# Scratch-tile placement in the expert overflow path, order of the differential-attention heads, and depth of the weight prefetch

A Trainium2 kernel in Tile, reviewed for correctness before it was run.

## The reference

~~~python
import math
import jax, jax.numpy as jnp
from jax import lax
import numpy as np
D_MODEL = 1024
BATCH = 1
SEQ = 256
DEPTH = 2
PLE_DIM = 256
BLOCK_Q = 128
DIFF_HEADS = 4
DIFF_DK = 64
DIFF_DV = 2 * DIFF_DK
RET_HEADS = 4
RET_DK = 64
RET_DV = 128
RET_CHUNK = 128
FOX_HEADS = 16
FOX_DH = D_MODEL // FOX_HEADS
REL_BUCKETS = 32
REL_MAX_DIST = 128
N_GROUPS = 4
EXPERTS_PER_GROUP = 4
N_EXPERTS = N_GROUPS * EXPERTS_PER_GROUP
TOP_K = 2
D_FF_EXPERT = D_MODEL // 2
DEEPNORM_ALPHA = (2 * DEPTH) ** 0.25
DEEPNORM_BETA = (8 * DEPTH) ** -0.25
LN_EPS = 1e-5
ROPE_BASE = 10000.0
A_QK = DIFF_HEADS * 2 * DIFF_DK
A_V = DIFF_HEADS * DIFF_DV
B_QK = RET_HEADS * RET_DK
B_V = RET_HEADS * RET_DV
EVEN_IN = 2 * A_QK + A_V + 2 * B_QK + 2 * B_V
EVEN_OUT = A_V + B_V
ODD_IN = 3 * FOX_HEADS * FOX_DH + FOX_HEADS
kernel_name = "hybrid_diffattn_retnet_fox_groupmoe"
def layer_norm(x, g, b):
    xf = x.astype(jnp.float32)
    mu = jnp.mean(xf, -1, keepdims=True)
    var = jnp.mean(jnp.square(xf - mu), -1, keepdims=True)
    return ((xf - mu) * lax.rsqrt(var + LN_EPS) * g.astype(jnp.float32) + b.astype(jnp.float32)).astype(x.dtype)
def head_rms_norm(y, g):
    yf = y.astype(jnp.float32)
    yf = yf * lax.rsqrt(jnp.mean(jnp.square(yf), -1, keepdims=True) + LN_EPS)
    return (yf * g.astype(jnp.float32)).astype(y.dtype)
def head_layer_norm(y, g):
    yf = y.astype(jnp.float32)
    mu = jnp.mean(yf, -1, keepdims=True)
    var = jnp.mean(jnp.square(yf - mu), -1, keepdims=True)
    return ((yf - mu) * lax.rsqrt(var + LN_EPS) * g.astype(jnp.float32)).astype(y.dtype)
def to_heads(t, n_heads):
    b, s, _ = t.shape
    return t.reshape(b, s, n_heads, -1).transpose(0, 2, 1, 3)
def merge_heads(t):
    b, h, s, d = t.shape
    return t.transpose(0, 2, 1, 3).reshape(b, s, h * d)
def rotary(x, pos):
    half = x.shape[-1] // 2
    inv = ROPE_BASE ** (-jnp.arange(half, dtype=jnp.float32) / half)
    ang = pos.astype(jnp.float32)[:, None] * inv[None, :]
    cos, sin = jnp.cos(ang), jnp.sin(ang)
    x1, x2 = x[..., :half], x[..., half:]
    return jnp.concatenate([x1 * cos - x2 * sin, x2 * cos + x1 * sin], -1).astype(x.dtype)
def t5_bucket(dist):
    max_exact = REL_BUCKETS // 2
    d = jnp.maximum(dist, 1).astype(jnp.float32)
    large = max_exact + (jnp.log(d / max_exact) / math.log(REL_MAX_DIST / max_exact)
                         * (REL_BUCKETS - max_exact)).astype(jnp.int32)
    large = jnp.minimum(large, REL_BUCKETS - 1)
    return jnp.where(dist < max_exact, dist, large)
def sweep_query_blocks(fn, seq):
    out = lax.map(fn, jnp.arange(seq // BLOCK_Q) * BLOCK_Q)
    n, b, h, q, d = out.shape
    return out.transpose(1, 2, 0, 3, 4).reshape(b, h, n * q, d)
def diff_attention(q1, q2, k1, k2, v, rel_bias, lam):
    seq = q1.shape[2]
    key_pos = jnp.arange(seq)
    scale = DIFF_DK ** -0.5
    def block(start):
        q_pos = start + jnp.arange(BLOCK_Q)
        dist = q_pos[:, None] - key_pos[None, :]
        causal = dist >= 0
        bias = jnp.moveaxis(rel_bias[t5_bucket(jnp.maximum(dist, 0))], -1, 0).astype(jnp.float32)
        def probs(q, k):
            qb = lax.dynamic_slice_in_dim(q, start, BLOCK_Q, axis=2)
            s = jnp.einsum('bhqd,bhkd->bhqk', qb, k).astype(jnp.float32) * scale + bias
            return jax.nn.softmax(jnp.where(causal, s, -jnp.inf), axis=-1)
        a = probs(q1, k1) - lam * probs(q2, k2)
        return jnp.einsum('bhqk,bhkd->bhqd', a.astype(v.dtype), v)
    return sweep_query_blocks(block, seq)
def retention(q, k, v):
    b, h, s, dk = q.shape
    dv = v.shape[-1]
    c = RET_CHUNK
    n = s // c
    log_g = jnp.log1p(-jnp.exp2(-5.0 - jnp.arange(h, dtype=jnp.float32)))
    j = jnp.arange(c, dtype=jnp.float32)
    rel = j[:, None] - j[None, :]
    decay_in = jnp.where(rel >= 0, jnp.exp(jnp.maximum(rel, 0.0)[None] * log_g[:, None, None]), 0.0)
    q_decay = jnp.exp((j + 1.0)[None] * log_g[:, None])
    k_decay = jnp.exp((c - 1.0 - j)[None] * log_g[:, None])
    chunk_decay = jnp.exp(c * log_g)
    qc = q.reshape(b, h, n, c, dk)
    kc = k.reshape(b, h, n, c, dk)
    vc = v.reshape(b, h, n, c, dv)
    scores = jnp.einsum('bhncd,bhnmd->bhncm', qc, kc) * decay_in[None, :, None]
    inner = jnp.einsum('bhncm,bhnme->bhnce', scores, vc)
    kv = jnp.einsum('bhnmd,bhnme->bhnde', kc * k_decay[None, :, None, :, None], vc)
    def step(state, kv_i):
        return chunk_decay[None, :, None, None] * state + kv_i, state
    init = jnp.zeros((b, h, dk, dv), kv.dtype)
    _, state_prev = lax.scan(step, init, jnp.moveaxis(kv, 2, 0))
    state_prev = jnp.moveaxis(state_prev, 0, 2)
    cross = jnp.einsum('bhncd,bhnde->bhnce', qc * q_decay[None, :, None, :, None], state_prev)
    return (inner + cross).reshape(b, h, s, dv).astype(v.dtype)
def forgetting_attention(q, k, v, log_f):
    seq = q.shape[2]
    key_pos = jnp.arange(seq)
    scale = FOX_DH ** -0.5
    cum = jnp.cumsum(log_f.astype(jnp.float32), axis=-1)
    def block(start):
        q_pos = start + jnp.arange(BLOCK_Q)
        causal = q_pos[:, None] >= key_pos[None, :]
        qb = lax.dynamic_slice_in_dim(q, start, BLOCK_Q, axis=2)
        cq = lax.dynamic_slice_in_dim(cum, start, BLOCK_Q, axis=2)
        s = (jnp.einsum('bhqd,bhkd->bhqk', qb, k).astype(jnp.float32) * scale
             + cq[..., :, None] - cum[..., None, :])
        pr = jax.nn.softmax(jnp.where(causal, s, -jnp.inf), axis=-1)
        return jnp.einsum('bhqk,bhkd->bhqd', pr.astype(v.dtype), v)
    return sweep_query_blocks(block, seq)
def even_mixer(x, w_in, w_out, lam_params, diff_g, ret_g, rel_bias, layer_idx):
    b, s, _ = x.shape
    u = x @ w_in
    cuts = np.cumsum([A_QK, A_QK, A_V, B_QK, B_QK, B_V])
    qa, ka, va, qb, kb, vb, gb = jnp.split(u, cuts, axis=-1)
    qa = qa.reshape(b, s, DIFF_HEADS, 2, DIFF_DK).transpose(0, 2, 3, 1, 4)
    ka = ka.reshape(b, s, DIFF_HEADS, 2, DIFF_DK).transpose(0, 2, 3, 1, 4)
    va = to_heads(va, DIFF_HEADS)
    lam_init = 0.8 - 0.6 * math.exp(-0.3 * layer_idx)
    lp = lam_params.astype(jnp.float32)
    lam = jnp.exp(jnp.sum(lp[0] * lp[1])) - jnp.exp(jnp.sum(lp[2] * lp[3])) + lam_init
    ya = diff_attention(qa[:, :, 0], qa[:, :, 1], ka[:, :, 0], ka[:, :, 1], va, rel_bias, lam)
    ya = head_rms_norm(ya, diff_g) * (1.0 - lam_init)
    pos = jnp.arange(s)
    qr = rotary(to_heads(qb, RET_HEADS), pos)
    kr = rotary(to_heads(kb, RET_HEADS), pos) * (RET_DK ** -0.5)
    yb = head_layer_norm(retention(qr, kr, to_heads(vb, RET_HEADS)), ret_g)
    yb = jax.nn.silu(gb) * merge_heads(yb)
    y = jnp.concatenate([merge_heads(ya).astype(x.dtype), yb.astype(x.dtype)], axis=-1)
    return y @ w_out
def odd_mixer(x, w_in, b_forget, w_out):
    u = x @ w_in
    width = FOX_HEADS * FOX_DH
    q, k, v, f_logit = jnp.split(u, [width, 2 * width, 3 * width], axis=-1)
    log_f = jax.nn.log_sigmoid((f_logit + b_forget).astype(jnp.float32)).transpose(0, 2, 1)
    y = forgetting_attention(to_heads(q, FOX_HEADS), to_heads(k, FOX_HEADS), to_heads(v, FOX_HEADS), log_f)
    return merge_heads(y) @ w_out
def grouped_moe(h, router_w, w_gate, w_up, w_down):
    b, s, _ = h.shape
    probs = jax.nn.softmax(jnp.einsum('bsd,de->bse', h, router_w).astype(jnp.float32), axis=-1)
    grp = probs.reshape(b, s, N_GROUPS, EXPERTS_PER_GROUP)
    grp_score = jnp.sum(lax.top_k(grp, TOP_K)[0], axis=-1)
    best = jnp.argmax(grp_score, axis=-1)
    in_group = jnp.repeat(jax.nn.one_hot(best, N_GROUPS, dtype=jnp.bool_), EXPERTS_PER_GROUP, axis=-1)
    vals, idx = lax.top_k(jnp.where(in_group, probs, -1.0), TOP_K)
    gates = vals / jnp.sum(vals, -1, keepdims=True)
    dense_gate = jnp.sum(jax.nn.one_hot(idx, N_EXPERTS, dtype=jnp.float32) * gates[..., None], axis=-2)
    dense_gate = dense_gate.astype(h.dtype)
    y = jnp.zeros_like(h)
    for e in range(N_EXPERTS):
        a = jax.nn.silu(h @ w_gate[e]) * (h @ w_up[e])
        y = y + dense_gate[..., e:e + 1] * (a @ w_down[e])
    return y
def setup_inputs(seed: int = 0) -> dict:
    key = jax.random.key(seed)
    ks = jax.random.split(key, 24)
    f32 = jnp.float32
    n_even = (DEPTH + 1) // 2
    n_odd = DEPTH // 2
    beta = DEEPNORM_BETA
    def nrm(k, shape, scale):
        return jax.random.normal(k, shape, f32) * scale
    even_cols = np.concatenate([np.ones(2 * A_QK), np.full(A_V, beta), np.ones(2 * B_QK),
                                np.full(B_V, beta), np.ones(B_V)]).astype(np.float32)
    odd_cols = np.concatenate([np.ones(2 * FOX_HEADS * FOX_DH), np.full(FOX_HEADS * FOX_DH, beta),
                               np.full(FOX_HEADS, 0.5)]).astype(np.float32)
    return {
        "x": nrm(ks[0], (BATCH, SEQ, D_MODEL), 1.0),
        "p": nrm(ks[1], (DEPTH, BATCH, SEQ, PLE_DIM), 1.0),
        "rel_bias": nrm(ks[2], (REL_BUCKETS, DIFF_HEADS), 0.5),
        "router_w": nrm(ks[3], (D_MODEL, N_EXPERTS), D_MODEL ** -0.5),
        "even_w_in": nrm(ks[4], (n_even, D_MODEL, EVEN_IN), D_MODEL ** -0.5) * jnp.asarray(even_cols),
        "even_w_out": nrm(ks[5], (n_even, EVEN_OUT, D_MODEL), beta * EVEN_OUT ** -0.5),
        "even_lambda": nrm(ks[6], (n_even, 4, DIFF_DK), 0.1),
        "even_diff_norm": 1.0 + nrm(ks[7], (n_even, DIFF_DV), 0.02),
        "even_ret_norm": 1.0 + nrm(ks[8], (n_even, RET_DV), 0.02),
        "odd_w_in": nrm(ks[9], (n_odd, D_MODEL, ODD_IN), D_MODEL ** -0.5) * jnp.asarray(odd_cols),
        "odd_b_forget": jax.random.uniform(ks[10], (n_odd, FOX_HEADS), f32, 1.0, 4.0),
        "odd_w_out": nrm(ks[11], (n_odd, FOX_HEADS * FOX_DH, D_MODEL), beta * D_MODEL ** -0.5),
        "ln_mix_g": 1.0 + nrm(ks[12], (DEPTH, D_MODEL), 0.02),
        "ln_mix_b": nrm(ks[13], (DEPTH, D_MODEL), 0.02),
        "ln_ffn_g": 1.0 + nrm(ks[14], (DEPTH, D_MODEL), 0.02),
        "ln_ffn_b": nrm(ks[15], (DEPTH, D_MODEL), 0.02),
        "moe_w_gate": nrm(ks[16], (DEPTH, N_EXPERTS, D_MODEL, D_FF_EXPERT), beta * D_MODEL ** -0.5),
        "moe_w_up": nrm(ks[17], (DEPTH, N_EXPERTS, D_MODEL, D_FF_EXPERT), beta * D_MODEL ** -0.5),
        "moe_w_down": nrm(ks[18], (DEPTH, N_EXPERTS, D_FF_EXPERT, D_MODEL), beta * D_FF_EXPERT ** -0.5),
        "ple_proj": nrm(ks[19], (DEPTH, PLE_DIM, D_MODEL), 0.5 * PLE_DIM ** -0.5),
        "ple_gate": nrm(ks[20], (DEPTH, D_MODEL, D_MODEL), D_MODEL ** -0.5),
    }
def reference(x, p, rel_bias, router_w, even_w_in, even_w_out, even_lambda, even_diff_norm,
              even_ret_norm, odd_w_in, odd_b_forget, odd_w_out, ln_mix_g, ln_mix_b,
              ln_ffn_g, ln_ffn_b, moe_w_gate, moe_w_up, moe_w_down, ple_proj, ple_gate):
    for i in range(DEPTH):
        j = i // 2
        if i % 2 == 0:
            mix = even_mixer(x, even_w_in[j], even_w_out[j], even_lambda[j], even_diff_norm[j],
                             even_ret_norm[j], rel_bias, i)
        else:
            mix = odd_mixer(x, odd_w_in[j], odd_b_forget[j], odd_w_out[j])
        h = layer_norm(DEEPNORM_ALPHA * x + mix.astype(x.dtype), ln_mix_g[i], ln_mix_b[i])
        ffn = grouped_moe(h, router_w, moe_w_gate[i], moe_w_up[i], moe_w_down[i])
        h = layer_norm(DEEPNORM_ALPHA * h + ffn, ln_ffn_g[i], ln_ffn_b[i])
        x = h + jax.nn.sigmoid(h @ ple_gate[i]) * (p[i] @ ple_proj[i])
    return x
_drawn_inputs = setup_inputs
def setup_inputs(seed=0):
    import zlib
    import numpy as np
    out = dict(_drawn_inputs(seed))
    spreads = {}
    factors = {}
    for name, (base, spread) in spreads.items():
        noise = np.random.default_rng([zlib.crc32(name.encode()), seed]).standard_normal(out[name].shape)
        drawn = base * np.exp(spread * noise) if base else spread * noise
        out[name] = __import__('jax').numpy.asarray(drawn.astype(out[name].dtype))
    for name, factor in factors.items():
        out[name] = (out[name] * factor).astype(out[name].dtype)
    return out
~~~

## The kernel before

This version deadlocked:

~~~text
DeadlockException: Deadlock detected!
Tile oaT_1850 (needed by I-1788, BassTileConditionalBlock from kernel.py::832) is waiting for a slot of tag 'aT' of pool 'mo0' (bufs=2); only 1 of that tag's slots is held (by aT_1649), but this control-flow block can't start until as many are free as its body uses.
Tile wt_4309 (needed by I-4310, InstDMACopy from kernel.py::153) is waiting for a slot of tag 'wt' (without tag= or offset=, a tile's tag is its name) of pool 'wp' (bufs=14); all of that tag's slots are held by wt_1754, wt_1756, wt_1758, wt_1760, wt_1762, wt_1764, wt_1766, wt_1768, wt_1770, wt_1772, wt_4268, wt_4270, wt_4305, wt_4307.
If the tiles on a line above must be live at the same time, raise bufs= for their tag or give some of them another tag.
  line 908, in kernel: with tile.TileContext(nc) as tc:
~~~

Parts that the change does not touch are left out, as marked.

~~~python
import math
from contextlib import ExitStack
import numpy as np
import concourse.bass as bass
import concourse.tile as tile
from concourse import mybir
from concourse._compat import with_exitstack
F32 = mybir.dt.float32
FR = mybir.dt.float32r
BF = mybir.dt.bfloat16
I32 = mybir.dt.int32
U32 = mybir.dt.uint32
AF = mybir.ActivationFunctionType
OP = mybir.AluOpType
AX = mybir.AxisListType
D = 1024
S = 256
FF = 512
NE = 16
CAP = 64
ALPHA = 4.0 ** 0.25
EPS = 1e-5
LAM_INIT = 0.8 - 0.6 * math.exp(-0.3 * 0)
NEG = -1e30
DEPTH = 2
# ... lines 26 to 51 left out
PLAN = plan()
AT = {k: i for i, k in enumerate(PLAN)}
NCHUNK = len(PLAN)
# ... lines 55 to 117 left out
P_MG, P_MB, P_FG, P_FB, P_DG, P_RG, P_RW, P_WF, P_END = 0, 16, 32, 48, 64, 65, 66, 194, 322
# ... lines 119 to 132 left out
def trunk(ctx: ExitStack, tc, w, xT_d, pT_d, prm_d, rows_d, rb_d, cst_d, e_d, dt_d, out):
    nc = tc.nc
    PE, ACT, DVE, POOL = nc.tensor, nc.scalar, nc.vector, nc.gpsimd
    const = ctx.enter_context(tc.tile_pool(name="const", bufs=1))
    big = ctx.enter_context(tc.tile_pool(name="big", bufs=1))
    wp = ctx.enter_context(tc.tile_pool(name="wp", bufs=NBUF))
    wsp = ctx.enter_context(tc.tile_pool(name="wsp", bufs=NSPL))
    small = ctx.enter_context(tc.tile_pool(name="small", bufs=2))
    psum = ctx.enter_context(tc.tile_pool(name="psum", bufs=4, space=bass.MemoryType.PSUM))
    dram = ctx.enter_context(tc.tile_pool(name="dram", bufs=1, space=bass.MemoryType.DRAM))
    def bank(tag, dt=F32):
        return psum.tile([128, 512], dt, name=tag, tag=tag)
    ahead = {}
    pos = [0]
    def fetch(n=1):
        for _ in range(n):
# ... lines 149 to 151 left out
            t = wp.tile([128, 2048], F32, name="wt", tag="wt")
# ... lines 153 to 159 left out
    cst = const.tile([128, C_END], F32, name="cst")
    prm = const.tile([128, P_END], F32, name="prm")
    def slot(i, name, dt=F32, shape=(128, 8, S)):
        return big.tile(list(shape), dt, name=name, tag=f"s{i}")
# ... lines 164 to 180 left out
    identr = const.tile([128, 128], FR, name="identr")
    DVE.tensor_copy(identr, ident)
    mhalf = const.tile([128, 8], F32, name="mhalf")
# ... lines 184 to 189 left out
    def wsplit(wt, j, n=512):
        src = wt.rearrange("p k n -> p (k n)")[:, j * 1024:(j + 1) * 1024]
        hi = wsp.tile([128, 1024], FR, name="whi", tag="whi")
        lo = wsp.tile([128, 1024], FR, name="wlo", tag="wlo")
# ... lines 194 to 215 left out
    def norm_stats(banks2, name):
        st = small.tile([128, 2, 6], F32, name=name + "st")
        for i in range(2):
            DVE.bn_stats(st[:, i, :], banks2[i])
        mv = small.tile([128, 2], F32, name=name + "mv")
        DVE.bn_aggr(mv, st)
        ve = small.tile([128, 1], F32, name=name + "ve")
        DVE.tensor_scalar(ve, mv[:, 1:2], EPS / ALPHA ** 2, None, op0=OP.add)
        rs = small.tile([128, 1], F32, name=name + "rs")
# ... lines 225 to 245 left out
    def even(x2, y2, acc):
        with ExitStack() as es:
            one = es.enter_context(tc.tile_pool(name="ev1", bufs=1))
            two = es.enter_context(tc.tile_pool(name="ev2", bufs=2))
# ... lines 250 to 253 left out
            rb = one.tile([33, 4], F32, name="rb")
            nc.scalar.dma_start(out=rb, in_=rb_d)
            em = tmp[0:33, 1280:1664]
            nc.scalar.dma_start(out=em, in_=e_d)
            dt = one.tile([128, 4, 256], F32, name="dt")
            nc.scalar.dma_start(out=dt.rearrange("p h t -> p (h t)"), in_=dt_d)
            lsum = one.tile([128, 2], F32, name="lsum")
            lscr = one.tile([128, 64], F32, name="lscr")
            for i in range(2):
                DVE.scalar_tensor_tensor(lscr, lam_p[:, 128 * i:128 * i + 64], 1.0,
                                         lam_p[:, 128 * i + 64:128 * i + 128], op0=OP.mult, op1=OP.mult,
                                         accum_out=lsum[:, i:i + 1])
            lexp = one.tile([128, 2], F32, name="lexp")
            ACT.activation(lexp, lsum, AF.Exp)
            nlam = one.tile([128, 1], F32, name="nlam")
            DVE.tensor_tensor(nlam, lexp[:, 1:2], lexp[:, 0:1], op=OP.subtract)
            DVE.tensor_scalar(nlam, nlam, LAM_INIT, None, op0=OP.subtract)
            qka = slot(4, "qka")
            qaT, kaT = qka[:, 0:4, :], qka[:, 4:8, :]
            for dst, c0 in ((qaT, 0), (kaT, 512)):
                wts = [take("ein", c0, kh) for kh in range(2)]
                bk = [bank("acc") for _ in range(2)]
                proj_T(bk, wts, x2, 4)
                for i in range(2):
                    ACT.activation(dst[:, 2 * i:2 * i + 2, :].rearrange("p b t -> p (b t)"), bk[i], AF.Copy,
                                   scale=0.125 if c0 == 0 else 1.0)
                if c0 == 0:
                    pb = bank("w")
                    PE.matmul(pb[0:4, 0:384], lhsT=rb, rhs=em, start=True, stop=True)
                    bt = tmp[0:4, 1664:2048]
                    DVE.tensor_copy(bt, pb[0:4, 0:384])
                    scr = dram.tile([4, 384], F32, name="scr")
                    nc.scalar.dma_start(out=scr, in_=bt)
                    sap = scr[:, :]
                    brev = tmp[:, 0:1024].rearrange("p (h k) -> p h k", h=4)
                    nc.scalar.dma_start(out=brev, in_=bass.AP(
                        tensor=sap.tensor, offset=sap.offset, ap=[[1, 128], [384, 4], [1, 256]]))
            bias = one.tile([128, 4, 384], F32, name="bias")
            for i in range(2):
                o = bank("w")
                PE.matmul(o, lhsT=cst[:, C_J:C_J + 128], rhs=brev[:, 2 * i:2 * i + 2, :].rearrange("p h k -> p (h k)"),
                          start=True, stop=True)
                o = o.rearrange("p (h k) -> p h k", h=2)
                DVE.tensor_copy(bias[:, 2 * i:2 * i + 2, 0:256], o)
                DVE.tensor_copy(bias[:, 2 * i:2 * i + 2, 256:384], o[:, :, 128:256])
            apT = {}
            def a_scores(h):
                t = two.tile([128, 2, 384], F32, name="t")
                for c in range(2):
                    s = bank("w")
                    r = slice(c * 64, c * 64 + 64)
                    PE.matmul(s[:, 0:256], lhsT=qaT[r, h, 128:256], rhs=kaT[r, h, :], start=True, stop=True)
                    PE.matmul(s[:, 256:384], lhsT=qaT[r, h, 0:128], rhs=kaT[r, h, 0:128], start=True, stop=True)
                    DVE.tensor_tensor(t[:, c, :], s[:, 0:384], bias[:, h, :], op=OP.add)
                nm = two.tile([128, 2, 2], F32, name="nm")
                DVE.tensor_reduce(nm[:, 1, :], t[:, :, 0:256], axis=AX.X, op=OP.max, negate=True)
                DVE.tensor_reduce(nm[:, 0, :], t[:, :, 256:384], axis=AX.X, op=OP.max, negate=True)
                rs = two.tile([128, 2, 2], F32, name="rs")
                for tt, c0, c1 in ((1, 0, 256), (0, 256, 384)):
                    for c in range(2):
                        ACT.activation(t[:, c, c0:c1], t[:, c, c0:c1], AF.Exp, bias=nm[:, tt, c:c + 1],
                                       accum_out=rs[:, tt, c:c + 1])
                ri = two.tile([128, 2, 2], F32, name="ri", bufs=4)
                DVE.reciprocal(ri, rs)
                co = two.tile([128, 2], F32, name="co")
                DVE.scalar_tensor_tensor(co, rs[:, :, 0], nlam, ri[:, :, 1], op0=OP.mult, op1=OP.mult)
                ap = t[:, 0, :]
                for tt, c0, c1 in ((1, 0, 256), (0, 256, 384)):
                    DVE.scalar_tensor_tensor(ap[:, c0:c1], t[:, 1, c0:c1], co[:, tt:tt + 1], t[:, 0, c0:c1],
                                             op0=OP.mult, op1=OP.add)
                pt = bank("w")
                PE.transpose(pt[:, 0:128], ap[:, 256:384], ident)
                PE.transpose(pt[:, 128:256], ap[:, 0:128], ident)
                PE.transpose(pt[:, 256:384], ap[:, 128:256], ident)
                aT = two.tile([128, 384], F32, name="aT", bufs=4)
                ACT.activation(aT, pt[:, 0:384], AF.Copy)
                apT[h] = (aT, ri)
            def tok(c0):
                wts = [take("ein", c0, kh) for kh in range(2)]
                bk = [bank("acc") for _ in range(2)]
                proj_tok(bk, wts, x2)
                return bk
            a_scores(0)
            qk = tok(1536)
            a_scores(1)
            rot = slot(3, "rot", shape=(128, 4, 512))
            for tt in range(2):
                q3 = qk[tt].rearrange("p (h d) -> p h d", d=64)
                ctb = cst[:, C_CT + 64 * tt:C_CT + 64 * tt + 64]
                stb = cst[:, C_ST + 64 * tt:C_ST + 64 * tt + 64]
                DVE.tensor_tensor(rot[:, tt, :].rearrange("p (h d) -> p h d", d=64), q3,
                                  ctb[:, None, :].to_broadcast([128, 8, 64]), op=OP.mult)
                sw = rot[:, 2 + tt, :].rearrange("p (h d) -> p h d", d=64)
                for i in range(2):
                    DVE.tensor_tensor(sw[:, :, 32 * i:32 * i + 32], q3[:, :, 32 - 32 * i:64 - 32 * i],
                                      stb[:, None, 32 * i:32 * i + 32].to_broadcast([128, 8, 32]), op=OP.mult)
                DVE.tensor_tensor(rot[:, tt, :], rot[:, tt, :], sw.rearrange("p h d -> p (h d)"), op=OP.add)
            va = tok(1024)
            va_sb = one.tile([128, 2, 512], F32, name="va_sb")
            for tt in range(2):
                ACT.activation(va_sb[:, tt, :], va[tt], AF.Copy)
            a_scores(2)
            qkT = one.tile([128, 4, 256], F32, name="qkT")
            for i in range(2):
                pt = bank("w").rearrange("p (b t) -> p b t", b=2)
                for b in range(2):
                    for tt in range(2):
                        c = (2 * i + b) * 128
                        PE.transpose(pt[:, b, tt * 128:(tt + 1) * 128], rot[:, tt, c:c + 128], ident)
                ACT.activation(qkT[:, 2 * i:2 * i + 2, :], pt, AF.Copy)
            vb = tok(2048)
            vg = slot(4, "vg", shape=(128, 4, 512))
            vb_sb, sg = vg[:, 0:2, :], vg[:, 2:4, :]
            for tt in range(2):
                ACT.activation(vb_sb[:, tt, :], vb[tt], AF.Copy)
            a_scores(3)
            sT = one.tile([128, 4, 384], F32, name="sT", tag="bias")
            for h in range(4):
                r = slice((h % 2) * 64, (h % 2) * 64 + 64)
                s = bank("w")
                PE.matmul(s[:, 0:256], lhsT=qkT[r, 2 + h // 2, 0:128], rhs=qkT[r, h // 2, :], start=True, stop=True)
                PE.matmul(s[:, 256:384], lhsT=qkT[r, 2 + h // 2, 128:256], rhs=qkT[r, h // 2, 128:256],
                          start=True, stop=True)
                DVE.tensor_tensor(sT[:, h, 0:256], s[:, 0:256], dt[:, h, :], op=OP.mult)
                DVE.tensor_tensor(sT[:, h, 256:384], s[:, 256:384], dt[:, h, 0:128], op=OP.mult)
            gb = tok(2560)
            for tt in range(2):
                ACT.activation(sg[:, tt, :], gb[tt], AF.Silu)
            def pv(src, v, tt, h, o):
                q = slice(h * 128, (h + 1) * 128)
                PE.matmul(o[:, q], lhsT=src[:, tt * 128:(tt + 1) * 128], rhs=v[:, 0, q], start=True, stop=tt == 0)
                if tt:
                    PE.matmul(o[:, q], lhsT=src[:, 256:384], rhs=v[:, 1, q], start=False, stop=True)
            yh, yl = slot(2, "yh", FR), slot(3, "yl", FR)
            y2.extend((yh, yl))
            gs = one.tile([128, 2], F32, name="gs")
            DVE.tensor_scalar(gs[:, 0:1], prm[:, P_DG:P_DG + 1], (1.0 - LAM_INIT) / ALPHA, None, op0=OP.mult)
            DVE.tensor_scalar(gs[:, 1:2], prm[:, P_RG:P_RG + 1], 1.0 / ALPHA, None, op0=OP.mult)
            def to_yT(src, k0, g, tt):
                pt = bank("w").rearrange("p (b t) -> p b t", b=4)
                for h in range(4):
                    PE.transpose(pt[:, h, :], src[:, h * 128:(h + 1) * 128], ident)
                c = slice(tt * 128, (tt + 1) * 128)
                ACT.activation(yh[:, k0:k0 + 4, c], pt, AF.Copy, scale=g)
                DVE.scalar_tensor_tensor(yl[:, k0:k0 + 4, c], pt, g, yh[:, k0:k0 + 4, c],
                                         op0=OP.mult, op1=OP.subtract)
            for tt in range(2):
                o = bank("w")
                for h in range(4):
                    pv(apT[h][0], va_sb, tt, h, o)
                ms = two.tile([128, 4], F32, name="ms")
                sq = two.tile([128, 128], F32, name="sq")
                for h in range(4):
                    ACT.activation(sq, o[:, h * 128:(h + 1) * 128], AF.Square, accum_out=ms[:, h:h + 1])
                ra = two.tile([128, 4], F32, name="ra")
                for h in range(4):
                    DVE.tensor_copy(ra[:, h:h + 1], apT[h][1][:, tt, 0:1])
                v = two.tile([128, 4], F32, name="v")
                DVE.tensor_tensor(v, ra, ra, op=OP.mult)
                DVE.tensor_tensor(v, v, ms, op=OP.mult)
                DVE.tensor_scalar(v, v, 1.0 / 128, EPS, op0=OP.mult, op1=OP.add)
                sc = two.tile([128, 4], F32, name="sc")
                rsqrt(sc, v)
                DVE.tensor_tensor(sc, sc, ra, op=OP.mult)
                y = two.tile([128, 512], F32, name="ya")
                DVE.tensor_tensor(y.rearrange("p (h d) -> p h d", h=4), o.rearrange("p (h d) -> p h d", h=4),
                                  sc[:, :, None].to_broadcast([128, 4, 128]), op=OP.mult)
                to_yT(y, 0, gs[:, 0:1], tt)
            for tt in range(2):
                o = bank("w")
                for h in range(4):
                    pv(sT[:, h, :], vb_sb, tt, h, o)
                st = two.tile([128, 4, 6], F32, name="bst")
                mv = two.tile([128, 4, 2], F32, name="bmv")
                for h in range(4):
                    DVE.bn_stats(st[:, h, :], o[:, h * 128:(h + 1) * 128])
                    DVE.bn_aggr(mv[:, h, :], st[:, h, :])
                v = two.tile([128, 4], F32, name="bv")
                DVE.tensor_scalar(v, mv[:, :, 1], EPS, None, op0=OP.add)
                sc = two.tile([128, 4], F32, name="bsc")
                rsqrt(sc, v)
                y = two.tile([128, 512], F32, name="ya")
                for h in range(4):
                    q = slice(h * 128, (h + 1) * 128)
                    DVE.tensor_scalar(y[:, q], o[:, q], mv[:, h, 0:1], sc[:, h:h + 1],
                                      op0=OP.subtract, op1=OP.mult)
                DVE.tensor_tensor(y, y, sg[:, tt, :], op=OP.mult)
                to_yT(y, 4, gs[:, 1:2], tt)
            out_proj(0, x2, y2, acc)
    def out_proj(l, x2, y2, acc):
        for tt in range(2):
            acc.append([bank("acc") for _ in range(2)])
        for tt in range(2):
            for k in range(8):
                for i in range(2):
                    PE.matmul(acc[tt][k // 4][:, (k % 4) * 128:(k % 4 + 1) * 128],
                              lhsT=x2[i][:, k, tt * 128:(tt + 1) * 128], rhs=identr,
                              start=k % 4 == 0 and i == 0, stop=False, skip_group_check=True)
        for kh in range(2):
            for nh in range(2):
                wt = take("wo", l, kh, nh)
                for u in range(2):
                    w2 = wsplit(wt, u)
                    for tt in range(2):
                        for kk in range(2):
                            k = 4 * kh + 2 * u + kk
                            mm3(acc[tt][nh], [t[:, k, tt * 128:(tt + 1) * 128] for t in y2],
                                [t[:, kk, :] for t in w2], False, k == 7)
    def odd(x2, y2, acc):
        with ExitStack() as es:
            one = es.enter_context(tc.tile_pool(name="od1", bufs=1))
            two = es.enter_context(tc.tile_pool(name="od2", bufs=2))
            bf_row = one.tile([128, 16], F32, name="bf_row")
            nc.scalar.dma_start(out=bf_row, in_=bass.AP(tensor=rows_d.tensor, offset=rows_d.offset + 256,
                                                        ap=[[0, 128], [1, 16]]))
            identb = one.tile([128, 128], BF, name="identb")
            DVE.tensor_copy(identb, ident)
            negm = one.tile([128, 128], BF, name="negm")
            DVE.tensor_scalar(negm, strict, NEG, None, op0=OP.mult)
            sel = one.tile([96, 16], BF, name="sel")
            DVE.tensor_tensor(sel, cst[0:96, C_ID:C_ID + 16], cst[0:96, C_ID + 32:C_ID + 48], op=OP.add)
            DVE.tensor_tensor(sel, sel, cst[0:96, C_ID + 64:C_ID + 80], op=OP.add)
            zf = bank("w").rearrange("p (t e) -> p t e", t=2)
# ... lines 477 to 481 left out
            z = one.tile([128, 2, 16], F32, name="z")
            DVE.tensor_tensor(z, zf[:, :, 0:16], bf_row[:, None, :].to_broadcast([128, 2, 16]), op=OP.add)
            az = one.tile([128, 2, 16], F32, name="az")
# ... lines 485 to 487 left out
            lf = one.tile([128, 2, 96], F32, name="lf")
# ... lines 489 to 495 left out
            cum3 = one.tile([96, 256], BF, name="cum3")
            res = one.tile([96, 256], F32, name="res")
            part = one.tile([96, 256], BF, name="part")
# ... lines 499 to 515 left out
            def qk_proj(g):
# ... lines 517 to 519 left out
                q = two.tile([128, 2, 256], F32, name="qT")
                k = two.tile([128, 2, 256], F32, name="kT")
# ... lines 522 to 524 left out
            def scores(g, b, q, k):
# ... lines 526 to 533 left out
                for i in range(2):
# ... lines 535 to 541 left out
                    nm = two.tile([128, 2], F32, name="nm", bufs=4)
                    DVE.tensor_reduce(nm[:, 1:2], s[:, 0:256], axis=AX.X, op=OP.max, negate=True)
                    DVE.tensor_reduce(nm[:, 0:1], s[:, 256:384], axis=AX.X, op=OP.max, negate=True)
                    p = two.tile([128, 384], F32, name="p", bufs=4)
                    rs = two.tile([128, 2], F32, name="rs", bufs=4)
# ... lines 547 to 549 left out
                    ri = two.tile([128, 2], F32, name="ri", bufs=4)
# ... lines 551 to 555 left out
                for i in range(2):
# ... lines 557 to 561 left out
                    t = two.tile([128, 384], F32, name="pT", bufs=4)
# ... lines 563 to 595 left out
    def router(l, hT, keep):
# ... lines 597 to 601 left out
        T = small.tile
# ... lines 603 to 650 left out
        M = new([2, 16], "r_M")
# ... lines 652 to 659 left out
        pos = keep.tile([128, 2, 16], F32, name="r_pos")
# ... lines 661 to 668 left out
        gate = keep.tile([128, 2, 16], F32, name="r_gate")
        DVE.tensor_tensor(gate, eq[:, :, 0, :], eq[:, :, 1, :], op=OP.add)
        fm = small.tile([1, 1], F32, name="r_fm")
        DVE.tensor_reduce(fm, pp[0:1, 32:48], axis=AX.X, op=OP.max)
        fi = keep.tile([1, 1], I32, name="r_fi")
        DVE.tensor_scalar(fi, fm, float(CAP), None, op0=OP.is_gt)
        return pos, gate, fi
    def moe(l, hT, n2, acc, keep, two, free):
            nh_, nl_ = n2
            pos, gate, fi = router(l, hT, keep)
            g0, b0 = P_MG + 8 * l, P_MB + 8 * l
            xg, aT, sT, gsl = {}, {}, {}, {}
            def gather(q):
                sel = two.tile([128, 2, 4 * CAP], FR, name="sel")
# ... lines 683 to 686 left out
                                      pos[:, tt, e, None].to_broadcast([128, 4, CAP]), op=OP.is_equal)
                xt = slot(free[q % 2], "xg")
                for kb in range(4):
                    o = bank("w").rearrange("p (b s) -> p b s", b=2)
                    for b in range(2):
                        k = 2 * kb + b
                        for tt in range(2):
                            for i in range(2):
                                PE.matmul(o[:, b, :], lhsT=n2[i][:, tt, k * 128:(k + 1) * 128], rhs=sel[:, tt, :],
                                          start=tt == 0 and i == 0, stop=tt == 1 and i == 1, skip_group_check=True)
                    for b in range(2):
                        k = 2 * kb + b
                        ACT.activation(xt[:, k, :], o[:, b, :], AF.Identity, bias=prm[:, b0 + k:b0 + k + 1],
                                       scale=prm[:, g0 + k:g0 + k + 1])
                xg[q] = xt
                o = bank("w").rearrange("p (b t) -> p b t", b=2)
                og = bank("w")
                s32 = sel.bitcast(F32)
                for b in range(2):
                    for tt in range(2):
                        c = slice(b * 128, (b + 1) * 128)
                        PE.transpose(o[:, b, tt * 128:(tt + 1) * 128], s32[:, tt, c], ident)
                        PE.matmul(og[:, 16 * b:16 * b + 16], lhsT=s32[:, tt, c], rhs=gate[:, tt, :],
                                  start=tt == 0, stop=tt == 1, skip_group_check=True)
                st = two.tile([128, 2, 256], FR, name="sT")
                DVE.tensor_copy(st, o)
                sT[q] = st
                gg = two.tile([128, 2], F32, name="gg")
                for i in range(2):
                    r = slice(64 * i, 64 * i + 64)
                    DVE.tensor_scalar(gg[r], og[r, 4 * q + i:4 * q + i + 19:18], 1.0 / ALPHA, None, op0=OP.mult)
                gsl[q] = gg
            def gate_up(p):
                ps = {}
                for n in ("g", "u"):
                    ps[n] = o = bank("w")
                    ws = {}
                    for kh in range(2):
                        for i in range(2):
                            ws[i, kh] = take(n, l, 2 * p + i, kh)
                    for k in range(8):
                        for i in range(2):
                            c = (p % 2) * 128 + 64 * i
                            PE.matmul(o[64 * i:64 * i + 64, :], lhsT=xg[p // 2][:, k, c:c + 64],
                                      rhs=ws[i, k // 4][:, k % 4, :], start=k == 0, stop=k == 7)
                a = two.tile([128, FF], F32, name="a")
                ACT.activation(a, ps["g"], AF.Silu)
                DVE.tensor_tensor(a, a, ps["u"], op=OP.mult)
                pt = bank("w")
                for f in range(4):
                    PE.transpose(pt[:, f * 128:(f + 1) * 128], a[:, f * 128:(f + 1) * 128], ident)
                t = two.tile([128, 4, 128], F32, name="aT")
                DVE.tensor_copy(t.rearrange("p f s -> p (f s)"), pt)
                aT[p] = t
            def down(p):
                ws = {}
                for fh in range(2):
                    for i in range(2):
                        ws[i, fh] = take("d", l, 2 * p + i, fh, n=1024)
                ob = [bank("w") for _ in range(2)]
                for f in range(4):
                    for nh in range(2):
                        for i in range(2):
                            PE.matmul(ob[nh][64 * i:64 * i + 64, :], lhsT=aT[p][:, f, 64 * i:64 * i + 64],
                                      rhs=ws[i, f // 2][:, f % 2, nh * 512:(nh + 1) * 512],
                                      start=f == 0, stop=f == 3)
                y2 = [wsp.tile([128, D], FR, name=n, tag=n) for n in ("whi", "wlo")]
                gg = gsl[p // 2][:, p % 2:p % 2 + 1]
                for nh in range(2):
                    c = slice(nh * 512, (nh + 1) * 512)
                    ACT.activation(y2[0][:, c], ob[nh], AF.Copy, scale=gg)
                    DVE.scalar_tensor_tensor(y2[1][:, c], ob[nh], gg, y2[0][:, c], op0=OP.mult, op1=OP.subtract)
                for tt in range(2):
                    for nh in range(2):
                        for i in range(2):
                            PE.matmul(acc[tt][nh], lhsT=sT[p // 2][:, p % 2, tt * 128:(tt + 1) * 128],
                                      rhs=y2[i][:, nh * 512:(nh + 1) * 512], start=p == 0 and i == 0,
                                      stop=p == 7 and i == 1, skip_group_check=True)
            def residual():
                for tt in range(2):
                    for k in range(8):
                        PE.matmul(acc[tt][k // 4][:, (k % 4) * 128:(k % 4 + 1) * 128],
                                  lhsT=hT[:, k, tt * 128:(tt + 1) * 128], rhs=ident, start=False, stop=False,
                                  skip_group_check=True)
            def overflow():
                T = two.tile
                og = T([128, 2, 16], F32, name="og", tag="og", bufs=1)
                DVE.tensor_scalar(og, pos, float(CAP), 1.0 / ALPHA, op0=OP.is_gt, op1=OP.mult)
                DVE.tensor_tensor(og, og, gate, op=OP.mult)
                for e in range(NE):
                    a = {}
                    for tt in range(2):
                        o = {}
                        for n in ("g", "u"):
                            o[n] = bank("w")
                            for k in range(8):
                                wt = wsp.tile([128, 512], F32, name="ow", tag="whi")
                                nc.sync.dma_start(out=wt, in_=w[AT[n, l, e, k // 4], :,
                                                               (k % 4) * 512:(k % 4 + 1) * 512])
                                PE.matmul(o[n], lhsT=hT[:, k, tt * 128:(tt + 1) * 128], rhs=wt,
                                          start=k == 0, stop=k == 7)
                        at = T([128, FF], F32, name="oa", tag="a")
                        ACT.activation(at, o["g"], AF.Silu)
                        DVE.scalar_tensor_tensor(at, at, og[:, tt, e:e + 1], o["u"], op0=OP.mult, op1=OP.mult)
                        pt = bank("w")
                        for f in range(4):
                            PE.transpose(pt[:, f * 128:(f + 1) * 128], at[:, f * 128:(f + 1) * 128], ident)
                        a[tt] = T([128, 4, 128], F32, name="oaT", tag="aT")
                        ACT.activation(a[tt].rearrange("p f s -> p (f s)"), pt, AF.Copy)
                    for f in range(4):
                        for nh in range(2):
                            wt = wsp.tile([128, 512], F32, name="ow", tag="whi")
                            c = (f % 2) * 1024 + nh * 512
                            nc.sync.dma_start(out=wt, in_=w[AT["d", l, e, f // 2], :, c:c + 512])
                            for tt in range(2):
                                PE.matmul(acc[tt][nh], lhsT=a[tt][:, f, :], rhs=wt, start=False, stop=False,
                                          skip_group_check=True)
            def pp():
                pT = two.tile([128, 2, S], F32, name="pT", tag="pT", bufs=1)
                nc.scalar.dma_start(out=pT, in_=pT_d[l])
                wpp = take("pp", l, n=1024)
                ppT = keep.tile([128, 8, S], F32, name="ppT")
                for kb in range(4):
                    pb = bank("w").rearrange("p (b t) -> p b t", b=2)
                    for b in range(2):
                        for k in range(2):
                            c = (2 * kb + b) * 128
                            PE.matmul(pb[:, b, :], lhsT=wpp[:, k, c:c + 128], rhs=pT[:, k, :],
                                      start=k == 0, stop=k == 1, skip_group_check=True)
                    DVE.tensor_copy(ppT[:, 2 * kb:2 * kb + 2, :], pb)
                return ppT
            for tt in range(2):
                acc.append([bank("acc") for _ in range(2)])
            gather(0)
            for p in range(8):
                gate_up(p)
                if p % 2 == 0 and p < 6:
                    gather(p // 2 + 1)
                if p:
                    down(p - 1)
                if p == 1:
                    residual()
                if p == 2:
                    fetch(NBUF - 4)
                    rv = nc.values_load(fi, min_val=0, max_val=1)
                    with tc.If(rv > 0):
                        overflow()
                if p == PPAT:
                    ppT = pp()
            down(7)
            return ppT
    def ple(l, h2T, h22, ppT, two):
        xh, xl = (slot(3, "xh", FR), slot(0, "xl", FR)) if l < DEPTH - 1 else (None, None)
        for nh in range(2):
            wts = [take("pg", l, nh, kh) for kh in range(2)]
            gb = [bank("acc") for _ in range(2)]
            proj_T(gb, wts, h22, 4)
            for i in range(2):
                k0 = 4 * nh + 2 * i
                th = two.tile([128, 2, S], F32, name="th", tag="a")
                ACT.activation(th, gb[i].rearrange("p (b t) -> p b t", b=2), AF.Tanh, scale=0.5)
                DVE.scalar_tensor_tensor(th, th, 1.0, ppT[:, k0:k0 + 2, :], op0=OP.add, op1=OP.mult)
                xn = two.tile([128, 2, S], F32, name="xn", tag="aT")
                DVE.scalar_tensor_tensor(xn, th, 0.5, h2T[:, k0:k0 + 2, :], op0=OP.mult, op1=OP.add)
                if xh is not None:
                    split(xh[:, k0:k0 + 2, :], xl[:, k0:k0 + 2, :], xn)
                    continue
                for tt in range(2):
                    po = bank("w")
                    for b in range(2):
                        PE.transpose(po[:, b * 128:(b + 1) * 128], xn[:, b, tt * 128:(tt + 1) * 128], ident)
                    ob = two.tile([128, 256], F32, name="ob", tag="a")
                    ACT.activation(ob, po[:, 0:256], AF.Copy)
                    nc.sync.dma_start(out=out[tt * 128:(tt + 1) * 128, k0 * 128:(k0 + 2) * 128], in_=ob)
        return xh, xl
    x2 = slot(0, "xh", FR), slot(1, "xl", FR)
    for k in range(4):
        split(x2[0][:, 2 * k:2 * k + 2, :], x2[1][:, 2 * k:2 * k + 2, :], x0[:, 2 * k:2 * k + 2, :])
    for l in range(DEPTH):
        acc, y2 = [], []
        (even if l == 0 else odd)(x2, y2, acc)
        with ExitStack() as es:
            keep = es.enter_context(tc.tile_pool(name=f"mk{l}", bufs=1))
            two = es.enter_context(tc.tile_pool(name=f"mo{l}", bufs=2))
            sx = (0, 1) if l == 0 else (3, 0)
            n = slot(sx[0], "n", shape=(128, 2, D))
            hT = slot(sx[1], "hT")
            layer_norm_T(acc, hT, P_MG + 8 * l, P_MB + 8 * l, n)
            n2 = slot(4, "nh", FR, (128, 2, D)), slot(2, "nl", FR, (128, 2, D))
            for tt in range(2):
                split(n2[0][:, tt, :], n2[1][:, tt, :], n[:, tt, :])
            acc = []
            ppT = moe(l, hT, n2, acc, keep, two, (sx[0], 3 - 2 * l))
            n = slot(3, "n", shape=(128, 2, D))
            h2T = slot(4, "h2T")
            h22 = slot(2, "h2h", FR), slot(1, "h2l", FR)
            layer_norm_T(acc, h2T, P_FG + 8 * l, P_FB + 8 * l, n, h22)
            x2 = ple(l, h2T, h22, ppT, two)
NBUF = 14
NSPL = 2
PPAT = 6
def kernel(**inputs):
    import concourse.bacc as bacc
    from concourse.bass_utils import run_bass_kernel_spmd
    inp = {k: np.asarray(v) for k, v in inputs.items()}
    c, e, dt = consts()
    arrays = {
        "in_w_dram": np.stack([piece(inp, k) for k in PLAN]),
        "in_xT_dram": inp["x"][0].T.reshape(8, 128, S).transpose(1, 0, 2),
        "in_pT_dram": inp["p"][:, 0].transpose(0, 2, 1).reshape(DEPTH, 2, 128, S).transpose(0, 2, 1, 3),
        "in_prm_dram": params(inp),
        "in_rows_dram": np.concatenate([inp["even_lambda"][0].reshape(-1), inp["odd_b_forget"][0]]),
        "in_rb_dram": np.concatenate([inp["rel_bias"], np.ones((1, 4), np.float32)], 0),
        "in_cst_dram": c,
        "in_e_dram": e,
        "in_dt_dram": dt,
    }
    arrays = {k: np.ascontiguousarray(v) for k, v in arrays.items()}
    nc = bacc.Bacc("TRN2", target_bir_lowering=False, num_devices=1, dynamic_dma_scratch_size=1024)
    args = [nc.dram_tensor(k, v.shape, mybir.dt.from_np(v.dtype), kind="ExternalInput").ap() for k, v in arrays.items()]
    args.append(nc.dram_tensor("out_0_dram", (S, D), F32, kind="ExternalOutput").ap())
    with tile.TileContext(nc) as tc:
        trunk(tc, *args)
    r = run_bass_kernel_spmd(nc, [arrays], core_ids=[0])
    return r.results[0]["out_0_dram"].reshape(1, S, D)
~~~

## The change

The change removes the build deadlock at the conditional overflow block of the expert layer. The block's transposed activations now live in the weight-split pool, which is idle at that point, so they no longer compete with the `aT` tile that the main expert loop still holds. The last attention head's scores are computed before slot 4 is handed from `qka` to `vg`. The weight ring also grows by one buffer so that more weight chunks can be in flight.

~~~diff
--- before.py
+++ after.py
@@ -360,14 +360,14 @@
                     for tt in range(2):
                         c = (2 * i + b) * 128
                         PE.transpose(pt[:, b, tt * 128:(tt + 1) * 128], rot[:, tt, c:c + 128], ident)
                 ACT.activation(qkT[:, 2 * i:2 * i + 2, :], pt, AF.Copy)
+            a_scores(3)
             vb = tok(2048)
             vg = slot(4, "vg", shape=(128, 4, 512))
             vb_sb, sg = vg[:, 0:2, :], vg[:, 2:4, :]
             for tt in range(2):
                 ACT.activation(vb_sb[:, tt, :], vb[tt], AF.Copy)
-            a_scores(3)
             sT = one.tile([128, 4, 384], F32, name="sT", tag="bias")
             for h in range(4):
                 r = slice((h % 2) * 64, (h % 2) * 64 + 64)
                 s = bank("w")
@@ -790,9 +790,9 @@
                         DVE.scalar_tensor_tensor(at, at, og[:, tt, e:e + 1], o["u"], op0=OP.mult, op1=OP.mult)
                         pt = bank("w")
                         for f in range(4):
                             PE.transpose(pt[:, f * 128:(f + 1) * 128], at[:, f * 128:(f + 1) * 128], ident)
-                        a[tt] = T([128, 4, 128], F32, name="oaT", tag="aT")
+                        a[tt] = wsp.tile([128, 4, 128], F32, name="oaT", tag="wlo")
                         ACT.activation(a[tt].rearrange("p f s -> p (f s)"), pt, AF.Copy)
                     for f in range(4):
                         for nh in range(2):
                             wt = wsp.tile([128, 512], F32, name="ow", tag="whi")
@@ -881,9 +881,9 @@
             h2T = slot(4, "h2T")
             h22 = slot(2, "h2h", FR), slot(1, "h2l", FR)
             layer_norm_T(acc, h2T, P_FG + 8 * l, P_FB + 8 * l, n, h22)
             x2 = ple(l, h2T, h22, ppT, two)
-NBUF = 14
+NBUF = 15
 NSPL = 2
 PPAT = 6
 def kernel(**inputs):
     import concourse.bacc as bacc
~~~

## The check

The check is the build for the chip, then a run in the instruction-level simulator with its race detector on. The run must end, and the outputs must be finite and agree with the reference within bounds. The ways it can end:

A. it passes
B. a data race: two accesses to the same memory (SBUF, PSUM or DRAM) that nothing orders, a PSUM bank conflict among them
C. a semaphore race: a wait that different increments can meet, or an increment or clear that is not ordered with a wait and can change what the wait sees
D. deadlock or hang: instructions wait on each other for ever, whether the build finds the cycle, the simulator stops, or the run times out
E. NaN or inf turns up in an output or on the way
F. wrong values: finite, but they differ from the reference by more than the check allows
G. a read of memory that was never written or still holds another tile's data, or an access out of bounds
H. the build refuses the kernel: no space, an operand or instruction that the hardware rules do not allow, or a check of the builder such as low-precision accumulation
I. the chip stops the program with an error

## The review, before the run

**Slots at the conditional block.** At `p == 2` the order is `gate_up(2)`, `gather(2)`, `down(1)`, then the `If`. `aT[2]` is live across the block because `down(2)` reads it at p=3. The old body wanted both `aT` slots, which is the reported deadlock.

The new line `a[tt] = wsp.tile([128, 4, 128], F32, name="oaT", tag="wlo")` needs two `wlo` slots, and NSPL is 2. The last earlier user of `whi` and `wlo` is `y2` in `down(1)`, whose readers are the acc matmuls before the `If`. The next user is `down(2)`, after it, and first writes of one tag keep code order. Both slots therefore come free.

The body's other tags:
- `whi`: 2 slots, same argument as `wlo`.
- `a`: `gate_up(2)`'s tile is freed by its four transposes, before the block.
- `og`: used only inside the block.
- `w`: all four banks are released by the end of `gather(2)` and `down(1)`.

Inside the body, each expert uses `a[0]` and `a[1]`, and both are released by that expert's down matmuls before the next expert writes. Two slots suffice. The 2 KiB tile fits the 4 KiB `wlo` slot.

**`gather(2)` against `down(1)`.** `sT[2]` needs `sT[0]`, which `down(1)` still reads. While it waits, `o` and `og` hold two `w` banks and `ob` takes the other two, for a total of four. It resolves. The old report agrees: only one `aT` was held, so `down(1)` had already run.

**Weight ring.** `fetch(NBUF - 4)` now brings 11 tiles ahead of the block. `gate_up(3)` takes 8 and `down(2)` takes 3 plus one fresh fetch. At most four tiles are gathered before their matmuls, and four slots remain. In the old report the full ring (10 prefetched plus 4 later tiles) followed from the blocked `If`: `gate_up(3)` could not get `w` banks ahead of it. Layer 1 repeats the same pattern.

**Moved `a_scores(3)`.** It reads `qaT`/`kaT` in slot 4 and `bias`. It now precedes `vg = slot(4, ...)` and still precedes `sT`, which reuses tag `bias`. It takes no weights, so the stream order is unchanged. `aT` and `ri` have `bufs=4` for four heads. This order is safer than the old one, where `vg`'s first write had to wait for later code.

**SBUF space, the place least to be trusted.** One more `wt` costs 8192 bytes per partition. The Trainium skill's SBUF page gives 224 KiB active per partition, less the descriptor scratch. Here `dynamic_dma_scratch_size=1024`, so about 228,350 bytes are usable.
- Ring: 15 × 8192 = 122,880.
- Five big slots: 40,960.
- `wsp`: 16,384.
- Constants: about 5,800, since part of them is not shown.
- Even layer, the widest phase by this estimate: `ev1` about 18.8 KB (`dt`, `bias`, `va_sb`, `qkT`) and `ev2` about 18.3 KB (`t`, `aT`, `ya`, `sq`).

The sum is near 223 KB and leaves roughly 5 KB for `small`. The router and norm temporaries probably need about 3 KB at two buffers. This is tight, but it appears to fit. The expert phase is about 10 KB smaller, and the odd phase also looks smaller. Keeping `vg` in slot 4 saves the 8 KB that the extra buffer spends.

**Numerics and PSUM.** Values do not change. `acc` is started once per bank at `p == 0 and i == 0`, and `residual` and `overflow` add with `start=False`. The overflow matmuls keep F32 operands on both sides. With 32 tokens per expert on average against CAP=64, the branch is probably not taken.

**Races.** Tile orders every conflicting access to this kernel's tiles. No manual semaphore or raw address is added, and the `scr` round trip through DRAM is untouched.

Chances: A 67%, B 2%, C 1%, D 9%, E 1%, F 4%, G 1%, H 14%, I 1%.

Forecast: A.

## The result

The version passed the check.

## Why

**What the earlier build shows.** In code order, `gate_up(2)` writes an `aT` tile. Then come `gather(2)`, `down(1)`, `fetch(NBUF - 4)` and the `If`. After that, `gate_up(3)` and `down(2)` follow, and `down(2)` is the last reader of `aT[2]`.

The waiter counts out as the first `oaT` of the body. From I-1788, `og` and its two vector instructions take 1789 to 1791. The gate bank and its eight tile, load and matmul triples take 1792 to 1816, and the up half takes 1817 to 1841. The next three are `at` and its two instructions, then `pt` and four transposes, so `oaT` is 1850 at `e = 0, tt = 0`. The holder `aT_1649` has a lower number and must be `gate_up(2)`'s tile, the only `aT` still needed after `down(1)`.

The block needed both `aT` slots before it could start. The reader that frees one is in `down(2)`, whose `ob` banks come after the block's `w` banks in tag order. So the block waited for `down(2)`, and `down(2)` waited for the block. The `wt` line of the report fits as a consequence: with `gate_up(3)` stuck behind the `w` banks, its prefetched weights were not consumed.

**Why `wlo` is free.** `a[tt] = wsp.tile([128, 4, 128], F32, name="oaT", tag="wlo")` needs two slots and `NSPL = 2`. The earlier `wlo` tiles are read by `down(1)`'s `acc` matmuls, before the block. The next is written in `down(2)`, after it. Within the body, an expert's two tiles are released by its own down matmuls before the next expert writes. A 2,048-byte tile fits the 4,096-byte slot.

Slip, not run: with `tag="whi"`, the two `oaT` tiles would hold both slots. The `ow` loads for the down projection would then have none, although only those matmuls release `oaT`.

**The moved head.** `a_scores(3)` now reads `qka` and `bias` before `vg` takes slot 4 and `sT` takes tag `bias`. Tile's releases order both handovers. The earlier report names no waiter here. The old order had room because `vb` sits in `acc` banks, which left `w` free for `a_scores(3)`.

Slip, not run: placed after the `sT` loop, the four `s` banks would wait for the slot of `bias`. `a_scores(3)`, the last reader of `bias`, would then find no `w` bank.

**The ring.** `fetch(NBUF - 4)` brings 11 tiles: eight for `gate_up(3)` and three for `down(2)`. With the four of `down(1)` possibly still live, that makes 15, which is the ring.

**Space.** The extra buffer costs 8,192 bytes per partition. The build accepted it, so it fits. The remaining margin is not shown, and the review's estimate includes constants from lines left out. A further buffer (not run) would need more than the roughly 5 KB that estimate leaves.

**Not settled.** The three edits were made together, so no run shows which of them the pass needed. The report and the slot count point to the `oaT` tag alone for the deadlock. It is also not shown whether `tc.If(rv > 0)` was taken. The average is 256 × 2 / 16 = 32 tokens per expert against `CAP = 64`, so the body's values may not have been exercised.

## On a chip

No run on a chip is shown, so the gain from the deeper ring and the overflow branch on real hardware stay open. The Trainium skill's PSUM page says that `has_written` bits carry over and that a mistake in the accumulation flags raises no error; by the code, each `acc` bank is started at `p == 0 and i == 0` and `overflow` adds with `start=False`, but only a chip run that takes the branch would test that there.

## The review in hindsight

The forecast was right. The deciding step was to list every tag of the conditional body and match it with what is live at `p == 2`: `aT[2]` held across the block, but `whi`, `wlo`, `a` and all four `w` banks released before it. It also explained the full weight ring as a result of the blocked `If`, not a second cause.

One sentence goes too far and one needs a limit. "Keeping `vg` in slot 4 saves the 8 KB that the extra buffer spends" credits the change with a saving, but `vg = slot(4, ...)` is the same line in both versions, so nothing was gained to offset the new buffer. "This order is safer than the old one" is right that `vg`'s first write no longer waits for later code, but the old order was not a fault that the report shows: it lists no waiter from the attention part, and its held `aT_1649` belongs to the expert layer after it, so the old order did proceed.

The space estimate left about 5 KB with some lines left out. The build settled that question; the sum alone did not.

## What to carry to other kernels

When scratch tiles inside a conditional block are given a tag, count for each tag the slots the body needs against the tiles live across the block, including those whose last reader comes after it. A tag whose other users all finish before the block, and start again only after it, is a candidate; check its slot count and tile size, and whether the body itself needs more slots of that tag while the scratch tiles are held. In a deadlock report with several lines, check whether one waiter is a consequence of another before raising any `bufs=`. When a ring grows, add up the partition bytes again for the widest phase.
